# A change to a kernel

A Trainium2 kernel in raw Bass for eight cores. Each change is traced through the code before it is run; then its result is given, and at the end why.

## The inputs

From the reference program:

~~~python
D_MODEL = 1024
BATCH = 32
SEQ = 2048
DEPTH = 1
CHUNK = 64
EXPAND = 2
E_TOTAL = EXPAND * D_MODEL
E_POOL = E_TOTAL // 2
E_CONV = E_TOTAL // 2
POOL_WINDOWS = (2, 4, 8, 16)
N_POOL_GROUPS = len(POOL_WINDOWS)
POOL_GROUP = E_POOL // N_POOL_GROUPS
CONV_K = 3
N_BRANCHES = 2
RMS_EPS = 1e-6
IN_SPLITS = (E_POOL, E_POOL,
             E_CONV, E_CONV, E_CONV, E_CONV,
             D_MODEL, D_MODEL)
IN_WIDTH = sum(IN_SPLITS)
kernel_name = "hybrid_pool_shortconv_gated_merge_adaln"
def setup_inputs(seed: int = 0) -> dict:
    key = jax.random.key(seed)
    ks = jax.random.split(key, 16)
    f32 = jnp.float32
    nrm = lambda k, shape, sc: jax.random.normal(k, shape, f32) * sc
    return {
        "x": nrm(ks[0], (BATCH, SEQ, D_MODEL), 1.0),
        "c": nrm(ks[1], (BATCH, D_MODEL), 1.0),
        "ada_w": nrm(ks[2], (DEPTH, D_MODEL, 3 * D_MODEL), 0.2 * D_MODEL ** -0.5),
        "ada_b": nrm(ks[3], (DEPTH, 3 * D_MODEL), 0.02),
        "norm_g": 1.0 + nrm(ks[4], (DEPTH, D_MODEL), 0.05),
        "w_in": nrm(ks[5], (DEPTH, D_MODEL, IN_WIDTH), D_MODEL ** -0.5),
        "b_in": nrm(ks[6], (DEPTH, IN_WIDTH), 0.02),
        "pool_w": nrm(ks[7], (DEPTH, N_POOL_GROUPS, POOL_GROUP, POOL_GROUP), POOL_GROUP ** -0.5),
        "pool_scale": 1.0 + nrm(ks[8], (DEPTH, E_POOL), 0.1),
        "conv_w": nrm(ks[9], (DEPTH, CONV_K, E_CONV), CONV_K ** -0.5),
        "conv_b": nrm(ks[10], (DEPTH, E_CONV), 0.02),
        "w_out_a": nrm(ks[11], (DEPTH, E_POOL, D_MODEL), E_POOL ** -0.5),
        "w_out_b": nrm(ks[12], (DEPTH, E_CONV, D_MODEL), E_CONV ** -0.5),
        "w_o": nrm(ks[13], (DEPTH, D_MODEL, D_MODEL), D_MODEL ** -0.5),
        "final_g": 1.0 + nrm(ks[14], (D_MODEL,), 0.05),
    }
~~~

## The kernel

This version passes the check below. Parts that the changes do not touch are left out, as marked.

~~~python
import itertools
import numpy as np
from contextlib import ExitStack
import concourse.bass as bass
import concourse.mybir as mybir
from concourse.bass_utils import run_bass_kernel_spmd
F32 = mybir.dt.float32
BF16 = mybir.dt.bfloat16
F16 = mybir.dt.float16
I32 = mybir.dt.int32
AF = mybir.ActivationFunctionType
ALU = mybir.AluOpType
D = 1024
SEQ = 2048
NCORES = 8
TP = 1024
# ... lines 17 to 20 left out
FP = 2
# ... lines 22 to 25 left out
    def __init__(self, sem, keys, by=1):
        self.sem = sem
        self.by = by
        self.at = {key: (i + 1) * by for i, key in enumerate(keys)}
# ... lines 30 to 56 left out
        for n, (side, g) in enumerate(pool_steps(p)):
# ... lines 58 to 70 left out
    return key[0] in "zo" and not (key[0] == "z" and key[1] == 0 and key[2] < 8)
# ... lines 72 to 80 left out
        self.before = {key: keys[i - size] if i >= size else None for i, key in enumerate(keys)}
    def of(self, s):
        return [key for key in self.keys if self.slot[key] == s]
# ... lines 84 to 90 stand in the diff
    return ("WXY"[r], n)
def set_chunks(name):
    kind, j = name
    return {"A": (2 * j, 2 * j + 1), "B": (8 + 2 * j, 9 + 2 * j), "X": (24 + j, 32 + j),
# ... lines 95 to 101 stand in the diff
    return [weight_of(k) for k in keys if k[1] == 0]
def build_nc(nseq):
    NT = nseq * SEQ
    NPASS = NT // TP
    LAST = NPASS - 1
    order = weight_order()
    place = {w: n for n, w in enumerate(order)}
    rec_of, home = {}, {}
# ... lines 110 to 114 left out
    dt_in = lambda n, sh: nc.dram_tensor(n, sh, F32, kind="ExternalInput").ap()
    x_d = dt_in("x", [NT, D])
    xt_d = dt_in("xT", [8, 128, NT])
# ... lines 118 to 127 left out
    rec_d = nc.dram_tensor("rec", [40, 128, 4096], F16, kind="Internal").ap()
# ... lines 129 to 131 left out
    with ExitStack() as st:
        sbt = lambda n, sh, dt: st.enter_context(nc.sbuf_tensor("sb_" + n, sh, dt))
        pst = lambda n, sh, dt: st.enter_context(nc.psum_tensor("ps_" + n, sh, dt))
        def signal(name, keys, by=1):
            return Signal(st.enter_context(nc.semaphore(name)), keys, by)
        hT = [sbt("hT%d" % i, [128, 8, TP], F16) for i in range(2)]
        ya = sbt("ya", [128, 8, TP], F16)
        yb = sbt("yb", [128, 8, TP], F16)
        mg = sbt("mg", [128, 8, TP], BF16)
# ... lines 141 to 148 left out
        Asc = sbt("Asc", [128, 8, nseq], F32)
# ... lines 150 to 152 left out
        invc = sbt("invc", [128, 16], F32)
# ... lines 154 to 156 left out
        nwt = sbt("nwt", [128, 64], F32)
# ... lines 158 to 161 left out
        XT = sbt("xt", [128, 1024], F32)
        TB = sbt("tb", [128, 1024], F32)
        G = [sbt("g%d" % i, [128, 1024], F32) for i in range(2)]
# ... lines 165 to 167 left out
        V = [sbt("v_%d" % i, [128, TP + 2], F32) for i in range(2)]
# ... lines 169 to 174 left out
        wset_flat = [wreg[:, s * 3584:(s + 1) * 3584] for s in range(4)]
# ... lines 176 to 184 left out
        tst = [sreg[:, i * 2048:(i + 1) * 2048] for i in range(3)]
# ... lines 186 to 192 stand in the diff
        XNB = [rb[:, i * 512:(i + 1) * 512].bitcast(F16) for i in range(2)]
        pw = fgbc[:].bitcast(F16).rearrange("p (g k n) -> p g k n", g=4, k=2)
        wv_t = mg[:].bitcast(F16)
        stage = [XT, TB, T1[0], T1[1], T2[0], T2[1], T3[0], T3[1]]
# ... lines 197 to 220 left out
        def seq_of(p):
            return (p * TP) // SEQ
        def new_seq(p):
            return p > 0 and seq_of(p) != seq_of(p - 1)
        prods = products(FP)
        zr = Ring(prods, NZ, 2)
        stream = [k for k in prods if uses_weights(k)]
# ... lines 228 to 232 left out
        def keeps(n):
            p, w = stream[n][1], weight_of(stream[n])
            return p == 1 if w in late else p == 0
# ... lines 236 to 247 left out
        fast = [(p, i) for p in range(FP, NPASS) for i in range(40)]
        passes = range(FP, NPASS)
# ... lines 250 to 254 left out
        groups = [(p, g) for p in range(NPASS) for side, g in pool_steps(p) if side == "A"]
# ... lines 256 to 258 left out
        plain = [(p, t) for p, t in tiles if p < LAST or t < 6]
# ... lines 260 to 266 stand in the diff
        half_done = signal("half_done", (6, 7))
# ... lines 268 to 281 left out
        p7_done = signal("p7_done", fast)
        p4_done = signal("p4_done", fast)
        p3_done = signal("p3_done", fast)
        o_keys = [(p, side, q) for p in passes for q in range(4) for side in "ab"]
        halves = [(p, t, h) for p in range(FP - 1, LAST) for t in range(8) for h in range(2)]
        half_tail = signal("half_tail", halves)
# ... lines 288 to 290 left out
        c1_read = signal("c1_read", [k for k in fast if SETS[k[1]][0] not in "ab"])
        gate_out = signal("gate_out", [(p, g) for p in passes for g in range(4)])
        sig_out = signal("sig_out", [(p, j) for p in passes for j in range(8)])
        c22_out = signal("c22_out", fast)
        c12_out = signal("c12_out", fast)
        v_out = signal("v_out", convs1)
        b_out = signal("b_out", convs1)
        o_read = signal("o_read", o_keys)
        o_out = signal("o_out", o_keys)
        half_read = signal("half_read", halves)
        s_out = signal("s_out", [(p, i) for p in passes for i in (3, 1, 2, 4)])
# ... lines 302 to 308 stand in the diff
        cast_a = signal("cast_a", [("w", 0), ("w", 1)] + [(m, 1) for m in range(7)] + [(7, 0), (7, 1)])
        tap2_out = signal("tap2_out", convs)
        h_out = signal("h_out", nexts)
        st_sq = signal("st_sq", nexts)
        y_sq = signal("y_sq", plain)
# ... lines 314 to 327 left out
        wo_out = signal("wo_out", [(b, k) for b in range(nseq) for k in range(8)])
# ... lines 329 to 336 left out
        dma = lambda name, keys: signal("d_" + name, keys, 16)
# ... lines 338 to 346 stand in the diff
            fill_keys[10 + i] = ["adaw"] + [("wo", b, k) for b in range(nseq) for k in range(8) if k % 6 == i]
        fill = [dma("fill%d" % h, fill_keys[h]) for h in range(16)]
# ... lines 349 to 362 left out
        gb_in = dma("gb", range(nseq))
# ... lines 364 to 369 stand in the diff
        stored = [dma("st%d" % i, [k for k in plain if tile_slot(*k) == i]) for i in range(6)]
# ... lines 371 to 393 left out
            return rows_in[tile_slot(p, t)]
# ... lines 395 to 401 stand in the diff
            return fill[7 + made.index(name) % 3](name)
        def sums_at(name):
# ... lines 404 to 411 stand in the diff
            return (Z[2][:, 0:512], Z[2][:, 512:1024], Z[3][:, 0:512])[(i + p - FP + 1) % 3]
        def ago(p, i, n):
            if i >= n:
                return (p, i - n)
            return (p - 1, i + 40 - n) if p > FP else None
# ... lines 417 to 432 left out
        def closing(t, n):
            at = 32 + 12 * (t - 6) + n
# ... lines 435 to 459 left out
        def tensor(e):
# ... lines 461 to 596 left out
            def tail_half(p, t, h):
                if (t, h) != (0, 0):
                    e.wait_ge(*half_read((p, t - 1 + h, 1 - h)))
                else:
                    e.wait_ge(*mg_out((p, 7)))
                    e.wait_ge(*wo_out((seq_of(p), 7)))
# ... lines 603 to 609 left out
                ins.then_inc(half_tail.sem, 1)
            lo, hi = slice(0, 512), slice(512, 1024)
            def source(p, i):
                kind = SETS[i][0]
                a, sums = {"a": (ya, SY["a"]), "b": (yb, SY["b"])}.get(kind, (hT[p % 2], SH))
                return {"11": a[:, 0:4, lo], "12": a[:, 4:8, lo], "22": a[:, 4:8, hi], "S1": a[:, 0:4, hi],
                        "S2": sums[2], "S3": sums[3], "S4": sums[4]}
# ... lines 617 to 623 stand in the diff
                if ago(p, i, 2):
                    e.wait_ge(*first_read(ago(p, i, 2)))
                else:
# ... lines 627 to 633 stand in the diff
                product(pair_of(i)[:, hi], wset[slots_of[p, i]], 1, source(p, i)["11"], True).then_inc(p1_done.sem, 1)
# ... lines 635 to 640 stand in the diff
            def p5(p, i):
                if ago(p, i, 3):
                    e.wait_ge(*c12_out(ago(p, i, 3)))
# ... lines 644 to 646 left out
                product(side_bank(p, i), wset[slots_of[p, i]], 3, source(p, i)["S1"], True)
            def p7(p, i):
                e.wait_ge(*sq_out((p, i)))
# ... lines 650 to 655 stand in the diff
                e.wait_ge(*c22_out((p, i)))
                product(side_bank(p, i), wset[slots_of[p, i]], 0, source(p, i)["S4"], False).then_inc(p3_done.sem, 1)
# ... lines 658 to 677 left out
                    p7(p, i)
# ... lines 679 to 685 stand in the diff
                    for key in conv_keys(0, 1):
# ... lines 687 to 690 left out
                else:
                    e.wait_ge(*h_out((p, 7)))
# ... lines 693 to 746 left out
        def scalar(e):
# ... lines 748 to 758 left out
            def conv(p, j):
# ... lines 760 to 767 left out
                e.activation(out=T1[q][:], in_=z_of(kc)[:], func=AF.Identity, bias=c_bin(24 + j),
                             scale=1.0).then_inc(read_sem(kc), 1)
# ... lines 770 to 775 left out
                e.activation(out=T2[q][:], in_=z_of(kg)[:], func=AF.Silu, bias=c_bin(40 + j),
                             scale=1.0).then_inc(read_sem(kg), 1)
# ... lines 778 to 788 left out
            def pool_value(p, g):
                for ci in range(2):
                    key = ("z", p, 2 * g + ci)
                    e.wait_ge(*ready(key))
                    at = chans.index((p, 2 * g + ci))
                    if at >= 2:
                        e.wait_ge(*ya_out(chans[at - 2]))
                    e.activation(out=U[ci][:, 16:TP + 16], in_=z_of(key)[:], func=AF.Identity,
                                 bias=bfold[:, 2 * g + ci:2 * g + ci + 1], scale=1.0).then_inc(read_sem(key), 1)
            def pool_gate(p, g):
                for oi in range(2):
# ... lines 800 to 805 left out
                    e.activation(out=T1[tr.slot[use]][:], in_=z_of(key)[:], func=AF.Silu, bias=c_bin(8 + c),
                                 scale=1.0).then_inc(read_sem(key), 1)
# ... lines 808 to 810 left out
            def square_tile(p, t):
# ... lines 812 to 819 left out
                square(tile_of(p, t), 0, 1024, nwt[:, 16 + 8 * q:17 + 8 * q], y_sq, (p, t), XT if p >= FP - 1 else junk)
            def shift_next(p, k):
                b = seq_of(p)
                e.wait_ge(*xf_out((p, k)))
# ... lines 824 to 830 stand in the diff
                q, last = tr.slot[use], tr.before[use]
                keys = merge_keys(p, j)
                for zk, ok in ((keys[0], keys[1]), (keys[2], keys[3])):
# ... lines 834 to 842 left out
                    e.activation(out=(T1 if side_a else T2)[q][:], in_=z_of(key)[:], func=AF.Sigmoid,
                                 bias=c_bin(key[2]), scale=1.0).then_inc(read_sem(key), 1)
# ... lines 845 to 903 left out
            def part_out(p, i, c0, c1, of):
                kind, j = SETS[i]
                src, dst = pair_of(i)[:, 512:1024], second(p, i)[:, c0:c1]
                if kind in "ab":
                    e.activation(out=dst, in_=src, func=AF.Copy, scale=1.0 / Y_SCALE[kind]).then_inc(of.sem, 1)
                else:
                    b = bfold[:, 2 * j + 1:2 * j + 2] if kind == "A" else c_bin(set_chunks(SETS[i])[1])
                    e.activation(out=dst, in_=src, func=AF.Identity, bias=b, scale=1.0).then_inc(of.sem, 1)
# ... lines 912 to 914 left out
            def sq(p, i):
                kind, j = SETS[i]
# ... lines 917 to 923 stand in the diff
                    e.wait_ge(*(taps_out((p, j - 2, 0)) if j >= 2 else mg_out((p - 1, 6 + j))))
# ... lines 925 to 931 stand in the diff
                    e.wait_ge(*(o_out((p, "a", j - 1)) if j else st_sem(p - 1, 5)((p - 1, 5))))
                elif kind == "b":
                    e.wait_ge(*(o_out((p, "b", j - 1)) if j else ya_out((p, 7))))
                elif j >= 3:
# ... lines 936 to 940 left out
            def sr(p, i):
                e.wait_ge(*p7_done((p, i)))
                part_out(p, i, 512, 1024, sr_out)
            def c1(p, i):
                kind, j = SETS[i]
                if kind in "ab":
                    return
                dst, func, bias = first(i)
# ... lines 949 to 955 stand in the diff
# ... lines 956 to 959 left out
                e.activation(out=dst, in_=pair_of(i)[:], func=func, bias=bias, scale=1.0).then_inc(c1_read.sem, 1)
# ... lines 961 to 964 left out
            def gate(p, g):
                e.wait_ge(*c12_out((p, 6 * g + 3)))
                e.activation(out=G[1][:], in_=G[1][:], func=AF.Silu).then_inc(gate_out.sem, 1)
            def merge_gate(p, i):
                t = second(p, i)
                e.wait_ge(*c12_out((p, i)))
                e.activation(out=t[:], in_=t[:], func=AF.Sigmoid).then_inc(sig_out.sem, 1)
            def fast_pass(p):
                for i in range(40):
                    n, r = divmod(i, 3)
                    if ago(p, i, 1):
                        sr(*ago(p, i, 1))
# ... lines 977 to 982 stand in the diff
                    if ago(p, i, 2) and SETS[ago(p, i, 2)[1]][0] == "M":
                        merge_gate(*ago(p, i, 2))
                    if 0 < i <= 24 and r == 0:
# ... lines 986 to 992 stand in the diff
                    if i in NEXT_AT and p < LAST:
                        shift_next(p + 1, NEXT_AT[i])
            for p in passes:
                fast_pass(p)
            sr(LAST, 39)
            merge_gate(LAST, 38)
            def square_piece(t, n, c0, c1):
                e.wait_ge(*p_add((t, n)))
                square(tile_of(LAST, t), c0, c1, closing(t, n), p_sq, (t, n), XT)
# ... lines 1002 to 1005 left out
            e.activation(out=nwt[:, 60:61], in_=invc[:, 0:1], func=AF.Sqrt)
# ... lines 1007 to 1017 left out
            e.activation(out=tile_of(LAST, 7)[:, 0:512], in_=T1[0][:, 0:512], func=AF.Copy,
                         scale=closing(7, root_col["y"])).then_inc(p_out_a.sem, 1)
            e.wait_ge(*p_out_a((7, 0)))
            e.dma_start(out=y_d[NT - 128:NT, 0:512], in_=tile_of(LAST, 7)[:, 0:512]).then_inc(end_stored.sem, 16)
        def vector(e):
            def form(name, k1, k2):
                at = made.index(name)
                o = sums_at(name)
                if at >= 3:
                    e.wait_ge(*t_kept(made[at - 3]))
                if 24 <= at < 27:
                    e.wait_ge(*(ya_out((1, 6 + at - 24)) if at < 26 else st_sq((2, 7))))
                if name[0] == "A":
                    e.wait_ge(*evicted(("fold", name[1], 0)))
                    e.wait_ge(*evicted(("fold", name[1], 1)))
                    c1, c2 = [hT[1][:, 2 * name[1] + i, :] for i in range(2)]
                else:
                    e.wait_ge(*w_in(wn[k1]))
                    e.wait_ge(*w_in(wn[k2]))
                    c1, c2 = w_flat(wn[k1]), w_flat(wn[k2])
                e.tensor_tensor(out=o[:, 0:512], in0=c2[:, 0:512], in1=c1[:, 0:512], op=ALU.subtract).then_inc(t_out.sem, 1)
                e.tensor_tensor(out=o[:, 1024:1536], in0=c2[:, 512:1024], in1=c2[:, 0:512],
                                op=ALU.subtract).then_inc(t_out.sem, 1)
                e.wait_ge(*t_out((name, 1)))
                e.tensor_tensor(out=o[:, 512:1024], in0=c2[:, 512:1024], in1=o[:, 0:512],
                                op=ALU.subtract).then_inc(t_out.sem, 1)
                e.wait_ge(*t_out((name, 3)))
                e.tensor_tensor(out=o[:, 1536:2048], in0=c1[:, 512:1024], in1=o[:, 512:1024],
                                op=ALU.subtract).then_inc(t_out.sem, 1)
# ... lines 1047 to 1052 left out
            def conv(p, j, chains):
                q = tr.slot["conv", p, j]
                kc, kv, kg, kb = conv_keys(p, j)
                v, t3 = V[q], T3[q]
# ... lines 1057 to 1097 left out
            def pool_value(p, g):
                for ci in range(2):
                    c = 2 * g + ci
                    u = U[ci]
                    at = chans.index((p, c))
# ... lines 1103 to 1110 left out
            def chain_steps(p, g, ci):
# ... lines 1112 to 1116 left out
                at = chans.index((p, c))
# ... lines 1118 to 1164 left out
            def merge(p, j):
# ... lines 1166 to 1182 left out
                                               op0=ALU.mult, op1=ALU.mult).then_inc(read_sem(kb), 1)
# ... lines 1184 to 1198 stand in the diff
                e.wait_ge(*wo_there(b, k))
                e.tensor_tensor(out=wo[:, k, :], in0=wo[:, k, :], in1=gbc1 if b else gbc0, op=ALU.mult).then_inc(wo_out.sem, 1)
# ... lines 1201 to 1206 left out
            def var_tile(p, t):
                s = nwt[:, 16 + 8 * (t % 2):17 + 8 * (t % 2)]
                e.wait_ge(*y_sq((p, t)))
# ... lines 1210 to 1283 left out
            def three_sums(a, sums, of):
                a11, a21, a22 = a[:, 0:4, 0:512], a[:, 0:4, 512:1024], a[:, 4:8, 512:1024]
                e.tensor_tensor(out=sums[3], in0=a11, in1=a21, op=ALU.subtract).then_inc(of(3)[0], 1)
# ... lines 1287 to 1289 left out
                e.tensor_tensor(out=sums[2], in0=a21, in1=a11, op=ALU.subtract).then_inc(of(2)[0], 1)
# ... lines 1291 to 1297 stand in the diff
                    e.wait_ge(*t_kept(("Y", 7)))
                    e.wait_ge(*y_sq((p - 2, 7)))
                    e.wait_ge(*wo_out((0, 7)))
# ... lines 1301 to 1307 stand in the diff
                if side == "a":
# ... lines 1309 to 1311 left out
                three_sums(ya if side == "a" else yb, SY[side], lambda n: sy_out((p, side, n)))
            def y_sum4(p, side):
                y = ya if side == "a" else yb
                e.wait_ge(*sy_out((p, side, 2)))
                e.tensor_tensor(out=SY[side][4], in0=y[:, 4:8, 0:512], in1=SY[side][2],
                                op=ALU.subtract).then_inc(sy_out.sem, 1)
# ... lines 1318 to 1322 left out
            def gate():
# ... lines 1324 to 1326 left out
                e.tensor_tensor(out=XF[1][:, 0:512].bitcast(BF16)[0:nseq, :], in0=z_of(key)[0:nseq, :],
                                in1=XF[0][0:nseq, :], op=ALU.add).then_inc(read_sem(key), 1)
# ... lines 1329 to 1379 left out
            def c12(p, i):
                e.wait_ge(*p3_done((p, i)))
                complete(p, i, second(p, i)[:, 0:512], c12_out)
            def o_first(p, i):
                side, q = SETS[i]
                t = T1[0] if side == "a" else T2m[2 * q % 3]
                e.wait_ge(*(c1_read((p, 24 + 4 * q)) if side == "a" else sig_out((p, 2 * q))))
                e.wait_ge(*p4_done((p, i)))
                e.scalar_tensor_tensor(out=t[:], in0=pair_of(i)[:], scalar=1.0 / Y_SCALE[side], in1=t[:], op0=ALU.mult,
                                       op1=ALU.mult).then_inc(o_read.sem, 1)
# ... lines 1390 to 1400 stand in the diff
                if two and SETS[two[1]][0] in "ab":
                    o_second(*two)
                    if SETS[two[1]][0] == "b":
                        merged(two[0], 2 * SETS[two[1]][1] + 1)
                if one and SETS[one[1]][0] in "ab":
                    o_first(*one)
                    if SETS[one[1]][0] == "b":
                        merged(one[0], 2 * SETS[one[1]][1])
            def add_half(p, t, h):
                d = tile_of(p, t)[:, h * 512:(h + 1) * 512]
                e.wait_ge(*xn_sem(p, t)((p, t)))
                e.wait_ge(*half_tail((p, t, h)))
                e.tensor_tensor(out=d, in0=Z[3][:, 512:1024], in1=d, op=ALU.add).then_inc(half_read.sem, 1)
            def fast_pass(p):
                def v_mult(n):
# ... lines 1416 to 1421 left out
                    e.wait_ge(*c12_out((p, 3 * n + 1)))
                    e.wait_ge(*c1_read((p, 3 * n + 1)))
# ... lines 1424 to 1432 left out
                def b_mult(n):
                    e.wait_ge(*taps_out((p, n, 0)))
                    e.wait_ge(*c12_out((p, 3 * n + 2)))
                    e.tensor_tensor(out=T1[n % 2][:], in0=T1[n % 2][:], in1=TB[:], op=ALU.mult).then_inc(b_out.sem, 1)
                def b_branch(n):
                    e.wait_ge(*b_out((p, n)))
                    e.wait_ge(*c1_read((p, 3 * n + 2)))
                    e.scalar_tensor_tensor(out=yb[:, n, :], in0=T1[n % 2][:], scalar=Y_SCALE["b"], in1=T2[n % 2][:],
                                           op0=ALU.mult, op1=ALU.mult).then_inc(yb_out.sem, 1)
# ... lines 1442 to 1448 stand in the diff
                    else:
                        e.memset(u[:, 0:16], 0.0).then_inc(halo_u.sem, 1)
                        e.wait_ge(*(c22_out if ci else c1_read)((p, 6 * g)))
# ... lines 1452 to 1457 left out
                def a_branch(g, oi):
                    c = 2 * g + oi
                    e.wait_ge(*res_out((p, c, 0 if p % 2 else 2)))
                    e.wait_ge(*(gate_out((p, g)) if oi else c1_read((p, 6 * g + 3))))
# ... lines 1462 to 1472 left out
                for n in range(9):
# ... lines 1474 to 1478 left out
                    if n > 0:
                        v_mult(n - 1)
                        if 1 < n < 8:
# ... lines 1482 to 1489 stand in the diff
                        add_half(p - 1, 0, 1)
# ... lines 1491 to 1515 left out
                tap(7, 0)
# ... lines 1517 to 1535 stand in the diff
                    h_sums(p + 1)
            for p in passes:
# ... lines 1538 to 1543 stand in the diff
            o_second(LAST, 39)
# ... lines 1545 to 1609 left out
        def gpsimd(e):
# ... lines 1611 to 1646 left out
            def root_tile(p, t):
                s = nwt[:, 16 + 8 * (t % 2):17 + 8 * (t % 2)]
# ... lines 1649 to 1654 stand in the diff
            e.memset(mhalf[:], -0.5).then_inc(const_out.sem, 1)
            e.memset(ident[:], 0.0).then_inc(const_out.sem, 1)
            e.wait_ge(*const_out("zero"))
            e.affine_select(out=ident[:], in_=ident[:], pattern=[[-1, 128]], compare_op=ALU.not_equal, fill=1.0,
# ... lines 1659 to 1689 left out
            for p in passes:
                for n in range(1, 8):
# ... lines 1692 to 1698 stand in the diff
            def load_w(n):
                if n >= len(stream) or from_input(n):
                    return
                w = weight_of(stream[n])
                e.wait_ge(*ready(stream[n - NSLOT]))
# ... lines 1704 to 1716 left out
            def load_rows(p, t):
# ... lines 1718 to 1732 left out
                elif p > FP:
                    e.wait_ge(*(st_sq((p, t - 1)) if t else st_sq((p - 1, 7))))
                    if p > FP + 1 or t > 1:
                        e.wait_ge(*(y_sq((p - 2, t - 2)) if t > 1 else y_sq((p - 3, 7))))
                elif t >= 2:
# ... lines 1738 to 1745 stand in the diff
                at = xf_slot(p, k)
                before = [n for n in nexts[0:nexts.index((p, k))] if xf_slot(*n) == at]
                if before:
# ... lines 1749 to 1755 stand in the diff
                e.wait_ge(*rs_kept(p))
                e.wait_ge(*chain_end(p - 1))
                e.dma_start(out=rb[:, 0:1024], in_=rs_d[p:p + 1, :].to_broadcast([128, 1024])).then_inc(rb_in.sem, 16)
# ... lines 1759 to 1761 left out
            def load_tile(p, t):
# ... lines 1763 to 1767 left out
                elif p == LAST and t >= 2:
                    e.wait_ge(*p3_done((LAST - 1, 38)))
# ... lines 1770 to 1781 left out
            def keep_wo(k):
# ... lines 1783 to 1785 left out
                e.dma_start(out=wob_d[k], in_=wo[:, k, :]).then_inc(fill[10 + k % 6].sem, 16)
            def load_wo(b, k):
                if k == 0:
                    e.wait_ge(*half_tail((b * (SEQ // TP) - 1, 7, 1)))
                    for i in range(8):
                        e.wait_ge(*wo_there(0, i))
                if k >= 6:
                    e.wait_ge(*wo_out((b, k - 6)))
                e.dma_start(out=wo[:, k, :], in_=wob_d[k]).then_inc(fill[10 + k % 6].sem, 16)
            def store_sums(name):
                e.wait_ge(*t_out((name, 4)))
                e.dma_start(out=rec_d[rec_of[name]][:, 2048:4096], in_=sums_at(name)).then_inc(
                    fill[7 + made.index(name) % 3].sem, 16)
            def keep_folded(g):
                store_sums(("A", g))
                store_sums(("B", g))
                e.wait_ge(*evicted(("fold", g, 0)))
                e.wait_ge(*evicted(("fold", g, 1)))
# ... lines 1804 to 1810 stand in the diff
                    for c in set_chunks(name):
                        n = kept_in[name[0] if name[0] in "ab" else "z", c]
                        e.wait_ge(*kept[n % NSLOT](n))
            def load_set(p, i):
                s = slots_of[p, i]
                if p == FP and i < 4:
                    low, high = 7168 * s, 7168 * (s + 1)
                    for k in range(NSLOT):
                        if 2048 * k < high and 2048 * (k + 1) > low:
                            n = max(m for m in range(len(stream)) if m % NSLOT == k)
                            e.wait_ge(*ready(stream[n]))
# ... lines 1822 to 1827 left out
                    if high > 24576:
# ... lines 1829 to 1837 stand in the diff
                elif i + 2 < 40:
                    load_set(p, i + 2)
                elif p < LAST:
                    load_set(p + 1, i - 38)
            def fast_pass(p):
                for i in range(24):
# ... lines 1844 to 1849 left out
                    if r == 2:
                        if 2 <= n < 7:
                            load_tile(p - 1, n + 1)
# ... lines 1853 to 1871 stand in the diff
                    if i in (35, 36):
                        load_tile(p, i - 35)
                    if i == 37 and p + 2 <= LAST:
# ... lines 1875 to 1881 stand in the diff
            for n in range(4):
                e.dma_start(out=wst[n], in_=ws_d[place[weight_of(stream[n])]]).then_inc(w_copy[n].sem, 16)
            for h in range(16):
                e.dma_start(out=astage[h], in_=adaw_d[h // 2][h % 2]).then_inc(fill[h].sem, 16)
            for p in range(FP):
# ... lines 1887 to 1925 left out
                for j in range(8):
# ... lines 1927 to 1945 left out
                    if p == 0 and j == 7:
# ... lines 1947 to 1955 stand in the diff
# ... lines 1956 to 1977 left out
def _host_layout(inputs, nseq, ncores, order):
# ... lines 1979 to 1989 left out
    adaw = np.ascontiguousarray(ada_w[:, 0:2048].reshape(8, 128, 2, 8, 128).transpose(3, 2, 1, 0, 4))
    adaw = adaw.reshape(8, 2, 128, 1024)
# ... lines 1992 to 2024 left out
~~~

## The check

Each version is built for the chip and then run in the instruction-level simulator with its race detector on. The run must end, and the outputs must be finite and agree with the reference within bounds. A version can fail by a data race, a semaphore race, a deadlock, NaN or inf, wrong values, a read of memory that it has not written, or a refusal by the build. The simulator fills memory that was never written with NaN and refuses most reads of bytes that still belong to an earlier tile.

## Change 1, to the kernel above

~~~diff
--- before.py
+++ after.py
@@ -84,7 +84,7 @@
 def set_name(i):
     if i >= 24:
         q, r = divmod(i - 24, 4)
-        return (("M", 2 * q), ("a", q), ("M", 2 * q + 1), ("b", q))[r]
+        return (("M", 2 * q), ("M", 2 * q + 1), ("a", q), ("b", q))[r]
     n, r = divmod(i, 3)
     if r == 0:
         return ("AB"[n % 2], n // 2)
@@ -95,7 +95,8 @@
             "Y": (40 + j, 16 + j), "M": (48 + j, 56 + j), "a": (2 * j, 2 * j + 1), "b": (2 * j, 2 * j + 1)}[kind]
 SETS = [set_name(i) for i in range(40)]
 Y_SCALE = {"a": 0.0625, "b": 0.015625}
-NEXT_AT = {27: 0, 29: 1, 30: 2, 32: 3, 33: 4, 35: 5, 36: 6, 38: 7}
+NEXT_AT = {28: 0, 29: 1, 31: 2, 32: 3, 34: 4, 35: 5, 37: 6, 38: 7}
+AT_NEXT = {k: i for i, k in NEXT_AT.items()}
 NEXT_OLD = ({2: (0, 1), 3: (2,), 4: (3, 4), 5: (5,), 6: (6, 7)}, {0: (0,), 1: (1,), 2: (2,), 3: (3,), 4: (4,), 5: (5,), 6: (6, 7)})
 def weight_order():
     keys = [k for k in products(1) if uses_weights(k) and k[0] in "zo"]
@@ -186,7 +187,7 @@
         tst_m = [b[:, 0:1024].bitcast(F16) for b in (U[0], U[1], TB)]
         junk = sreg[:, 6144:7168].bitcast(BF16)
         gbc0 = sreg[:, 7168:8192].bitcast(BF16)
-        gbc1 = XT[:, 0:512].bitcast(BF16)
+        gbc1 = mg[:, 5, :]
         XTs = [XT, TB]
         XF = G
         rb = SB
@@ -260,7 +261,9 @@
         seqs = list(range(nseq))
         nexts = [(p, k) for p in range(1, NPASS) for k in range(8)]
         def xf_slot(p, k):
-            return k % 2 if p <= FP else 0
+            return k % 2
+        def xf_of(p, k):
+            return G[k % 2][:] if p <= FP or k % 2 == 0 else mg[:, 6:8, :].rearrange("p k n -> p (k n)").bitcast(F32)
         z_done = [signal("z_done%d" % s, zr.of(s) + [k for k in closing_z if closing_at[k] == s]) for s in range(NZ)]
         z_read = [signal("z_read%d" % s, zr.of(s) + [k for k in closing_z if closing_at[k] == s]) for s in range(NZ)]
         ada_done = signal("ada_done", range(8))
@@ -302,7 +305,7 @@
         sy_out = signal("sy_out", [(p, side, i) for p in passes for side in "ab" for i in (3, 1, 2, 4)])
         made = [n for g in (3, 2, 1, 0) for n in (("A", g), ("B", g))]
         made += [("XY"[i], j) for j in range(8) for i in range(2)]
-        made += [n for j in range(8) for n in [("M", j)] + ([("a", j // 2), ("b", j // 2)] if j % 2 == 0 else [])]
+        made += [("M", j) for j in range(8)]
         t_out = signal("t_out", [(name, i) for name in made for i in (1, 2, 3, 4)])
         xs_sq = signal("xs_sq", range(8))
         sc_out = signal("sc_out", ["silu"])
@@ -338,9 +341,15 @@
         cv_in = dma("cv", ["in"])
         ct_in = dma("ct", ["in"])
         slots_of = {k: (3, 0, 1, 2)[k[1] % 4] for k in fast}
+        branch_sets = [(FP, i) for i in range(40) if SETS[i][0] in "ab"]
         fill_keys = {h: ["adaw"] for h in range(16)}
         for s in range(4):
-            fill_keys[s] = ["adaw"] + [k for k in fast if slots_of[k] == s]
+            fill_keys[s] = ["adaw"]
+            for k in fast:
+                if slots_of[k] == s:
+                    fill_keys[s] += [k, k + ("B12",)] if k in branch_sets else [k]
+        for i in range(2):
+            fill_keys[4 + i] = ["adaw"] + branch_sets[i::2]
         for i in range(3):
             fill_keys[7 + i] = ["adaw"] + [name for n, name in enumerate(made) if n % 3 == i]
         for i in range(6):
@@ -364,6 +373,7 @@
         wo_in = [dma("wo%d" % k, ["in"]) for k in range(8)]
         xt_in = [dma("xt%d" % i, [k for k in nexts if (k[1] % 6 if k[0] == 1 else k[1] % 2 if k[0] <= FP else 0) == i])
                  for i in range(2)]
+        ws_out = signal("ws_out", [k + (n,) for k in branch_sets for n in (1, 3, 2, 4)])
         rs_kept = dma("rs", range(1, NPASS))
         rb_in = dma("rb", range(1, NPASS))
         xf_in = [dma("xf%d" % i, [k for k in nexts if xf_slot(*k) == i]) for i in range(2)]
@@ -395,7 +405,9 @@
         def st_sem(p, t):
             return stored[tile_slot(p, t)]
         def set_in(key):
-            return fill[slots_of[key]](key)
+            return fill[slots_of[key]](key + ("B12",) if key in branch_sets else key)
+        def sums_kept(key):
+            return fill[4 + branch_sets.index(key) % 2](key)
         def wo_there(b, k):
             return fill[10 + k % 6](("wo", b, k))
         def t_kept(name):
@@ -404,8 +416,7 @@
             return (tst_m if made.index(name) >= 24 else tst)[made.index(name) % 3]
         def taken(n):
             w = weight_of(stream[n])
-            formed = keeps(n) if w[0] == "z" else stream[n][1] == 1
-            return t_out((home[w][0], 4)) if formed and w[0] != "f" else None
+            return t_out((home[w][0], 4)) if w[0] == "z" and keeps(n) else None
         def pair_of(i):
             return Z[i % 2]
         def side_bank(p, i):
@@ -617,7 +628,7 @@
             def sum_made(p, i, n):
                 if i == 0:
                     e.wait_ge(*s_out((p, n)))
-                elif i in (25, 27):
+                elif i in (26, 27):
                     e.wait_ge(*sy_out((p, SETS[i][0], n)))
             def p1(p, i):
                 e.wait_ge(*set_in((p, i)))
@@ -627,7 +638,7 @@
                     e.wait_ge(*evicted(zr.of(i)[-1]))
                 if i == 0:
                     e.wait_ge(*h_out((p, 7)))
-                elif i == 25:
+                elif i == 26:
                     e.wait_ge(*ya_out((p, 7)))
                 elif i == 27:
                     e.wait_ge(*yb_out((p, 7)))
@@ -635,6 +646,8 @@
             def p6(p, i):
                 e.wait_ge(*s1_out((p, i)))
                 sum_made(p, i, 2)
+                if (p, i) in branch_sets:
+                    e.wait_ge(*ws_out((p, i, 2)))
                 product(pair_of(i)[:, hi], wset[slots_of[p, i]], 4, source(p, i)["S2"], False).then_inc(p6_done.sem, 1)
             def p2(p, i):
                 product(pair_of(i)[:, lo], wset[slots_of[p, i]], 2, source(p, i)["12"], False)
@@ -650,6 +663,8 @@
                 product(pair_of(i)[:, hi], wset[slots_of[p, i]], 5, source(p, i)["S3"], False).then_inc(p7_done.sem, 1)
             def p4(p, i):
                 e.wait_ge(*sr_out((p, i)))
+                if (p, i) in branch_sets:
+                    e.wait_ge(*ws_out((p, i, 4)))
                 product(pair_of(i)[:, hi], wset[slots_of[p, i]], 6, source(p, i)["22"], False).then_inc(p4_done.sem, 1)
             def p3(p, i):
                 sum_made(p, i, 4)
@@ -679,7 +694,7 @@
             def closing_free(t):
                 if t >= 4:
                     return evicted(("tail", LAST, t - 4))
-                return (c1_read((LAST, 38)), c12_out((LAST, 38)), o_read((LAST, "b", 3)), c12_out((LAST, 39)))[t]
+                return (o_read((LAST, "a", 3)), c12_out((LAST, 38)), o_read((LAST, "b", 3)), c12_out((LAST, 39)))[t]
             opening()
             for p in range(FP):
                 if p == 0:
@@ -824,7 +839,7 @@
                 if p == 1:
                     e.wait_ge(*fold_kept[k // 2](1))
                     e.wait_ge(*t_out((("A", k // 2), 4)))
-                e.activation(out=hT[p % 2][:, k, :], in_=XF[xf_slot(p, k)][:], func=AF.Identity, scale=1.0,
+                e.activation(out=hT[p % 2][:, k, :], in_=xf_of(p, k), func=AF.Identity, scale=1.0,
                              bias=mod[:, k, b:b + 1]).then_inc(h_out.sem, 1)
             def merge(p, j):
                 use = ("merge", p, j)
@@ -917,7 +932,7 @@
                 if kind == "A":
                     e.wait_ge(*ya_out(chans[chans.index((p, 2 * j + 1)) - 2]))
                     if p == FP and j == 0:
-                        e.wait_ge(*t_kept(made[37]))
+                        e.wait_ge(*t_kept(made[31]))
                 elif kind == "B":
                     e.wait_ge(*(ya_out((p, 2 * j - 1)) if j else h_out((p, 7))))
                 elif kind == "X":
@@ -925,7 +940,7 @@
                 elif kind == "Y":
                     if (p, j) == (FP, 0):
                         e.wait_ge(*st_sq((p, 7)))
-                        e.wait_ge(*t_kept(made[38]))
+                        e.wait_ge(*t_kept(made[29]))
                     else:
                         e.wait_ge(*(b_out((p, j - 1)) if j else b_out((p - 1, 7))))
                 elif kind == "a":
@@ -949,7 +964,7 @@
                 if kind == "A":
                     e.wait_ge(*ya_out(chans[chans.index((p, 2 * j)) - 2]))
                     if p == FP and j == 0:
-                        e.wait_ge(*t_kept(made[39]))
+                        e.wait_ge(*t_kept(made[30]))
                 elif kind == "B":
                     e.wait_ge(*(ya_out((p, 2 * j - 2)) if j else h_out((p, 6))))
                 elif kind in "XY":
@@ -977,6 +992,8 @@
                     s1(p, i)
                     if i < 24 and r == 1 and p < LAST:
                         square_next(p + 1, n)
+                    if i == 25:
+                        e.activation(out=nwt[:, 61:62], in_=invc[:, 0:1], func=AF.Sigmoid)
                     if ago(p, i, 1):
                         c1(*ago(p, i, 1))
                     sq(p, i)
@@ -986,7 +1003,7 @@
                         tap2(p, n - 1)
                     if i < 24 and r == 1 and n > 0:
                         square_tile(p - 1, n - 1)
-                    if i == 24:
+                    if i == 26:
                         square_tile(p - 1, 7)
                     if i < 24 and r == 2 and n % 2 == 1:
                         gate(p, n // 2)
@@ -1184,15 +1201,12 @@
                 e.wait_ge(*evicted(ka))
                 e.wait_ge(*evicted(kb))
                 e.tensor_tensor(out=mg[:, j, :], in0=V[q][:, 0:TP], in1=T2[q][:], op=ALU.add).then_inc(mg_out.sem, 1)
-                if p == 1 and j % 2 == 0:
-                    for side in "ab":
-                        form((side, j // 2), ("o", 1, side, j), ("o", 1, side, j + 1))
             def scale_next(p, k):
                 b = seq_of(p)
-                xf = XF[xf_slot(p, k)]
+                xf = xf_of(p, k)
                 e.wait_ge(*xf_in[xf_slot(p, k)]((p, k)))
                 e.wait_ge(*rb_in(p))
-                e.scalar_tensor_tensor(out=xf[:], in0=xf[:], scalar=Asc[:, k, b:b + 1], in1=rb[:, 0:1024],
+                e.scalar_tensor_tensor(out=xf, in0=xf, scalar=Asc[:, k, b:b + 1], in1=rb[:, 0:1024],
                                        op0=ALU.mult, op1=ALU.mult).then_inc(xf_out.sem, 1)
             def scale_wo(b, k):
                 e.wait_ge(*gb_in(b))
@@ -1291,7 +1305,7 @@
             def h_sums(p):
                 e.wait_ge(*h_out((p, 7)))
                 if p > FP:
-                    e.wait_ge(*p7_done((p - 1, 38)))
+                    e.wait_ge(*p7_done((p - 1, 37)))
                 else:
                     e.wait_ge(*t_kept(("Y", 6)))
                     e.wait_ge(*t_kept(("X", 7)))
@@ -1301,7 +1315,7 @@
                 three_sums(hT[p % 2], SH, lambda n: s_out((p, n)))
             def h_sum4(p):
                 if p > FP:
-                    e.wait_ge(*p3_done((p - 1, 38)))
+                    e.wait_ge(*p3_done((p - 1, 37)))
                 e.wait_ge(*s_out((p, 2)))
                 e.tensor_tensor(out=SH[4], in0=hT[p % 2][:, 4:8, 0:512], in1=SH[2], op=ALU.subtract).then_inc(s_out.sem, 1)
             def y_sums(p, side):
@@ -1390,11 +1404,15 @@
             def o_second(p, i):
                 side, q = SETS[i]
                 t = T1[1] if side == "a" else T2m[(2 * q + 1) % 3]
-                e.wait_ge(*(c1_read((p, 26 + 4 * q)) if side == "a" else sig_out((p, 2 * q + 1))))
+                e.wait_ge(*(c1_read((p, 25 + 4 * q)) if side == "a" else sig_out((p, 2 * q + 1))))
                 e.wait_ge(*c12_out((p, i)))
                 e.tensor_tensor(out=t[:], in0=second(p, i)[:, 0:1024], in1=t[:], op=ALU.mult).then_inc(o_out.sem, 1)
             def merged(p, j):
                 e.wait_ge(*(o_out if j % 2 else o_read)((p, "b", j // 2)))
+                if j == 5 and new_seq(p):
+                    e.wait_ge(*wo_out((seq_of(p), 7)))
+                if j >= 6 and p < LAST:
+                    e.wait_ge(*h_out((p + 1, 7)))
                 e.tensor_tensor(out=mg[:, j, :], in0=T1[j % 2][:], in1=T2m[j % 3][:], op=ALU.add).then_inc(mg_out.sem, 1)
             def branches(p, i):
                 one, two = ago(p, i, 1), ago(p, i, 2)
@@ -1442,7 +1460,7 @@
                 def halo(g, ci):
                     c, u = 2 * g + ci, U[ci]
                     if p == FP and g == 0:
-                        e.wait_ge(*t_kept(made[(39, 37)[ci]]))
+                        e.wait_ge(*t_kept(made[(30, 31)[ci]]))
                     e.wait_ge(*ya_out(chans[chans.index((p, c)) - 2]))
                     if p % 2 == 1:
                         e.tensor_copy(out=u[:, 0:16], in_=Uh[:, c, :]).then_inc(halo_u.sem, 1)
@@ -1482,8 +1500,8 @@
                             norm_tile(p - 1, n - 2)
                         some(chains, 1)
                     else:
+                        branches(p, 0)
                         h_sum4(p)
-                        branches(p, 0)
                     if n == 8:
                         break
                     if n == 1:
@@ -1517,19 +1535,21 @@
                 b_mult(7)
                 b_branch(7)
                 for i in range(26, 40):
+                    if i == 28:
+                        y_sum4(p, "b")
+                    if p < LAST and i in NEXT_AT:
+                        scale_next(p + 1, NEXT_AT[i])
                     complete_ago(i)
                     branches(p, i)
                     if i == 26:
-                        y_sum4(p, "a")
                         y_sums(p, "b")
                     if i == 27:
-                        y_sum4(p, "b")
+                        y_sum4(p, "a")
+                    if i == 29:
                         norm_tile(p - 1, 6)
                         var_tile(p - 1, 7)
-                    if i == 28:
+                    if i == 31:
                         norm_tile(p - 1, 7)
-                    if p < LAST and i in NEXT_AT:
-                        scale_next(p + 1, NEXT_AT[i])
                     if new_seq(p) and 28 <= i < 36:
                         scale_wo(seq_of(p), i - 28)
                 if p < LAST:
@@ -1538,6 +1558,7 @@
                 fast_pass(p)
             c22(LAST, 39)
             c12(LAST, 38)
+            o_second(LAST, 38)
             o_first(LAST, 39)
             merged(LAST, 6)
             c12(LAST, 39)
@@ -1649,6 +1670,16 @@
                 e.wait_ge(*y_var((p, t)))
                 e.tensor_tensor(out=nwt[:, 17 + 8 * (t % 2):18 + 8 * (t % 2)], in0=s, in1=mhalf[:, 0:1],
                                 op=ALU.pow).then_inc(y_rs.sem, 1)
+            def form_branch_sums(p, i):
+                w = wset_flat[slots_of[p, i]]
+                b22, b11, b21, t1, t2, t3, t4 = [w[:, m * 512:(m + 1) * 512] for m in range(7)]
+                e.wait_ge(*set_in((p, i)))
+                e.tensor_tensor(out=t1, in0=t4, in1=b11, op=ALU.subtract).then_inc(ws_out.sem, 1)
+                e.tensor_tensor(out=t3, in0=b22, in1=t4, op=ALU.subtract).then_inc(ws_out.sem, 1)
+                e.wait_ge(*ws_out((p, i, 1)))
+                e.tensor_tensor(out=t2, in0=b22, in1=t1, op=ALU.subtract).then_inc(ws_out.sem, 1)
+                e.wait_ge(*ws_out((p, i, 2)))
+                e.tensor_tensor(out=t4, in0=b21, in1=t2, op=ALU.subtract).then_inc(ws_out.sem, 1)
             def root_row(p):
                 e.wait_ge(*st_var(p))
                 e.tensor_tensor(out=stat[:, 2, :], in0=stat[:, p % 2, :], in1=mhalf[:], op=ALU.pow).then_inc(st_rs.sem, 1)
@@ -1692,7 +1723,14 @@
                     root_tile(p - 1, n - 1)
                 if p < LAST:
                     root_row(p + 1)
-                root_tile(p - 1, 7)
+                if p == FP:
+                    for q in range(4):
+                        form_branch_sums(p, 26 + 4 * q)
+                        form_branch_sums(p, 27 + 4 * q)
+                        if q == 0:
+                            root_tile(p - 1, 7)
+                else:
+                    root_tile(p - 1, 7)
             for t in range(6):
                 root_tile(LAST, t)
         def sync(e):
@@ -1738,8 +1776,6 @@
                     e.wait_ge(*st_sq((p, t - 2)))
                 else:
                     e.wait_ge(*st_sq((p - 1, 7)))
-                if t == 0 and p - 2 >= FP and new_seq(p - 2):
-                    e.wait_ge(*wo_out((seq_of(p - 2), 7)))
                 src = x_d[p * TP:(p + 1) * TP, :].rearrange("(q t) d -> t q d", t=8)[t]
                 e.dma_start(out=stat_tile(p, t)[:], in_=src).then_inc(xt_sem(p, t).sem, 16)
             def load_columns(p, k):
@@ -1749,7 +1785,9 @@
                     e.wait_ge(*h_out(before[-1]))
                 if p > FP and k == 0:
                     e.wait_ge(*ya_out((p - 1, 6)))
-                e.dma_start(out=XF[at][:], in_=xt_d[k][:, p * TP:(p + 1) * TP]).then_inc(xf_in[at].sem, 16)
+                if p > FP and k == 1:
+                    e.wait_ge(*half_tail((p - 2, 7, 1)))
+                e.dma_start(out=xf_of(p, k), in_=xt_d[k][:, p * TP:(p + 1) * TP]).then_inc(xf_in[at].sem, 16)
             def spread_rows(p):
                 e.wait_ge(*st_rs(p))
                 e.dma_start(out=rs_d[p].rearrange("(q t) -> q t", t=8), in_=stat[:, 2, :]).then_inc(rs_kept.sem, 16)
@@ -1804,7 +1842,8 @@
                 for i in range(2):
                     e.dma_start(out=kept_place(("f", 2 * g + i)), in_=hT[1][:, 2 * g + i, :]).then_inc(fold_kept[g].sem, 16)
             def kept_all(name):
-                e.wait_ge(*t_kept(name))
+                if name[0] not in "ab":
+                    e.wait_ge(*t_kept(name))
                 if name[0] == "A":
                     e.wait_ge(*fold_kept[name[1]](1))
                 else:
@@ -1829,9 +1868,21 @@
                         e.wait_ge(*st_sem(0, 7)((0, 7)))
                 else:
                     e.wait_ge(*p3_done(ago(p, i, 4)))
+                if ago(p, i, 4) in branch_sets:
+                    e.wait_ge(*sums_kept(ago(p, i, 4)))
                 if p == FP:
                     kept_all(SETS[i])
+                if (p, i) in branch_sets:
+                    e.dma_start(out=wset_flat[s][:, 0:1536], in_=rec_d[i][:, 512:2048]).then_inc(fill[s].sem, 16)
+                    e.dma_start(out=wset_flat[s][:, 3072:3584], in_=rec_d[i][:, 0:512]).then_inc(fill[s].sem, 16)
+                    return
+                if (FP, i) in branch_sets:
+                    e.wait_ge(*sums_kept((FP, i)))
                 e.dma_start(out=wset_flat[s], in_=rec_d[i][:, 512:4096]).then_inc(fill[s].sem, 16)
+            def keep_sums(p, i):
+                e.wait_ge(*ws_out((p, i, 4)))
+                e.dma_start(out=rec_d[i][:, 2048:4096],
+                            in_=wset_flat[slots_of[p, i]][:, 1536:3584]).then_inc(fill[4 + branch_sets.index((p, i)) % 2].sem, 16)
             def load_ahead(p, i):
                 if (p, i) == (FP, 0):
                     load_set(p, 2)
@@ -1853,19 +1904,22 @@
                         if n < 7 and p < LAST:
                             load_rows(p + 1, n + 1)
                 for i in range(24, 40):
-                    if p < LAST and i - 1 in NEXT_AT and NEXT_AT[i - 1] < 7:
-                        load_columns(p + 1, NEXT_AT[i - 1] + 1)
+                    if p < LAST and i - 1 in NEXT_AT and NEXT_AT[i - 1] < 6:
+                        load_columns(p + 1, NEXT_AT[i - 1] + 2)
                     load_ahead(p, i)
+                    if (p, i) in branch_sets:
+                        keep_sums(p, i)
                     if i == 24 and p < LAST:
                         load_columns(p + 1, 0)
                         spread_rows(p + 1)
+                        load_columns(p + 1, 1)
                     if i == 25 and new_seq(p):
                         load_gate_row(seq_of(p))
                     if new_seq(p) and 26 <= i < 34:
                         load_wo(seq_of(p), i - 26)
-                    if i == 28:
+                    if i == 30:
                         store_tile(p - 1, 6)
-                    if i == 29:
+                    if i == 32:
                         store_tile(p - 1, 7)
                     if p == LAST and 29 <= i < 35:
                         load_tile(p, i - 27)
@@ -1875,7 +1929,7 @@
                         load_rows(p + 2, 0)
             def load_gate_row(b):
                 if b > 0:
-                    e.wait_ge(*y_sq((b * (SEQ // TP) - 1, 7)))
+                    e.wait_ge(*half_tail((b * (SEQ // TP) - 1, 7, 1)))
                 e.dma_start(out=gbc1 if b else gbc0, in_=gd_d[b:b + 1, :].to_broadcast([128, 1024])).then_inc(gb_in.sem, 16)
             for t in range(8):
                 e.dma_start(out=stage[t][:], in_=x_d[t * 128:(t + 1) * 128, :]).then_inc(rows_in[t].sem, 16)
@@ -1947,9 +2001,6 @@
                         load_rows(2, 1)
                     if p == 1:
                         store_sums(("M", j))
-                        if j % 2 == 0:
-                            store_sums(("a", j // 2))
-                            store_sums(("b", j // 2))
                     if p == 1 and j == 5:
                         load_set(FP, 0)
             for p in passes:
~~~

### Trace

1. Hunks, in order.
- `set_name`: per q the sets become M 2q (24+4q), M 2q+1 (25+4q), a (26+4q), b (27+4q). `NEXT_AT` is rescheduled.
- `gbc1` moves from XT to `mg[:, 5, :]`. `xf_slot`/`xf_of` give odd k of later passes `mg[:, 6:8]`.
- `made` loses the a/b names. `fill_keys`, `ws_out`, `set_in` and `sums_kept` change for sets 26, 27, 30, 31 and so on in pass FP.
- Tensor: waits for 26/27, `ws_out` waits in p6 and p4, `closing_free`.
- Scalar: `xf_of`, renumbered `made` indices, a Sigmoid into `nwt[:, 61:62]`, `square_tile(p - 1, 7)` at 26.
- GpSimd: `form_branch_sums`. Sync: `load_set` in two pieces, `keep_sums`, columns two ahead, gate row, stores.

2. Branch sums: is the arithmetic the old one? `form` gave c2lo−c1lo, c2hi−t1, c2hi−c2lo and c1hi−t2, stored as t1, t2, t3, t4. The set holds rec columns 512:4096 as b22, b11, b21, t1..t4, so rec 0:512 is B12, loaded into the t4 place (3072:3584). New: t1 = B12−b11, t3 = b22−B12, t2 = b22−t1, t4 = b21−t2. These match. t4 is overwritten after `ws_out((p, i, 2))`, the third count in key order 1, 3, 2, 4, so both readers of B12 are done. SBUF operands on GpSimd are legal.

3. Semaphores of these sets. Two DMAs add 32 on `fill[s]`; `set_in` waits for the second key, so only the full total passes. The next load into the slot waits `p3_done` and `sums_kept` of the set four back. Keeps on fill 4 (a sets) and fill 5 (b sets) are ordered: `load_set(30)` waits the keep of 26 before `keep_sums(30)`. Sync at i=26 loads 28 and then waits `ws_out` of 26; GpSimd needs only set 26, loaded at i=24. This closes.

4. `mg[:, 5]` as gate row. The load waits `half_tail` of the previous pass's last half. `merged(p, 5)` comes at vector i=37 and waits `wo_out((seq, 7))`, whose last `scale_wo` is at i=35. This closes.

5. `mg[:, 6:8]` as XF. The k=1 load waits `half_tail((p - 2, 7, 1))`; the k=3, 5, 7 loads wait `h_out` of the preceding user of that slot. `merged(p, 6)` and `merged(p, 7)` run in the next pass, after `h_out((p + 1, 7))`. Two bf16 rows of 1024 bitcast to 1024 F32. k=7 is loaded at sync i=36 after the shift of k=5 at scalar i=35, ahead of `scale_next` at 38. This closes.

6. `sy_out` and the moved sums. The signal line stands as context: `for side in "ab" for i in (3, 1, 2, 4)`. Its first pass therefore means a3=1, a1=2, a2=3, a4=4, b3=5, b1=6, b2=7, b4=8. `Signal` gives each key its position, and all increments come from the vector engine.
Old order at i=26 was `y_sum4(p, "a")` and then `y_sums(p, "b")`, which matches the keys. New order is `y_sums(p, "b")` at 26, `y_sum4(p, "a")` at 27 and `y_sum4(p, "b")` at 28. The real increments are a3, a1, a2, b3, b1, b2, a4, b4.

7. What follows inside `y_sums(p, "b")` at p=FP? On entry the count is 3. `three_sums` issues sums[3] with an increment, making 4, while key b3 is worth 5. The next lines (1287 to 1289) are left out. Printed facts bound them: `source` takes "S1" from `a[:, 0:4, hi]`, the a21 place itself, so key 1 is the sum written over a21. Then `sums[2]` reads `in0=a21`. That is a same-engine read after write.
The Trainium skill's VectorE page says that the automatic DRAIN after each op does not make such a read safe and that a semaphore between the two removes the stale read. The kernel waits this way elsewhere: `e.wait_ge(*t_out((name, 1)))` in `form`, `e.wait_ge(*sy_out((p, side, 2)))` in `y_sum4`. A wait on `of(1)` for b asks for 6, while the count after b1 is 5; a wait on `of(3)` asks for 5 while the count is 4.

8. Can anything else raise the count? Only `three_sums` and `y_sum4` touch `sy_out`, both on the vector engine, and `y_sum4(p, "a")` is behind the blocked wait. The vector engine then waits on itself at i=26. Tensor p3(26) waits `c22_out((p, 26))`, which vector would give only in a later trip, so the other engines stop behind it.

9. If the unseen lines held no such wait: tensor `sum_made(26, 4)` waits for 4, which b3 would meet instead of a4. `sums[2]` would then read a21 with no wait after the write over it, a race rather than a hang. The in-place a21 makes a wait there much the likelier.

10. End of the last pass. Scalar still has `merge_gate(LAST, 38)` in a line outside every hunk. Set 38 is now ("a", 3), not M 7. It waits `c12_out((LAST, 38))` and writes a Sigmoid in place on `second(LAST, 38)`, while the new `o_second(LAST, 38)` on vector reads that buffer after the same `c12_out`. Nothing printed orders the two, so this is a second fault, a data race, far later than pass FP.

11. Remaining places. `closing_free(0)` reads `o_read((LAST, "a", 3))`, right for bank pair 0 of set 38. `h_sums` uses 37, the last M set. The Sigmoid on `nwt[:, 61:62]` reads `invc`, which the same engine already uses. `load_rows` drops its `wo_out` wait along with XT's role as gate row. These close.

12. Ranking. The `sy_out` order is met first, in pass FP at vector i=26, on every schedule. With the wait that the in-place a21 needs, vector waits for a count that only it could raise, and the run stops. The race on set 38 lies in the last pass and would not be reached. The expected failure is a deadlock; the remaining doubt is between that and a race, should the left-out lines hold no wait.

Verdict before the run: it deadlocks (chance of passing: 3 in 100).

### Result

The version deadlocked.

~~~text
DeadlockException: Deadlock detected!
simulate(): machine quiescent with 5 timeline(s) still parked — deadlock:
  Core 0: DVE waits for an instruction of its own.
  Core 0: DVE is stuck at I-18294 (EventSemaphore, just before kernel.py:1302): sy_out (Sem130) is 4 and must be >= 5. DVE I-18295 (TensorTensor, kernel.py:1302) would add 1, but comes 1 instruction after this wait, on the same engine; 43 more instructions would add to it.
  Core 0: PL is stuck at I-22092 (EventSemaphore, just before kernel.py:1671): y_var (Sem156) is 15 and must be >= 16. DVE I-18342 (TensorScalarPtr, kernel.py:1224) would add 1, but comes 48 instructions after I-18294, where DVE is stuck; 46 more instructions would add to it.
  Core 0: SP is stuck at I-22846 (EventSemaphore, just after kernel.py:1832): p3_done (Sem114) is 26 and must be >= 27. PE I-4602 (Matmult, kernel.py:605) would add 1, but comes 32 instructions after I-4570, where PE is stuck; 213 more instructions would add to it.
  Core 0: PE is stuck at I-4570 (EventSemaphore, just before kernel.py:605): sy_out (Sem130) is 4 and must be >= 7. DVE I-18295 (TensorTensor, kernel.py:1302) would add 1, but comes 1 instruction after I-18294, where DVE is stuck; 43 more instructions would add to it.
  Core 0: ACT is stuck at I-13984 (EventSemaphore, just before kernel.py:923): p6_done (Sem111) is 27 and must be >= 28. PE I-4575 (Matmult, kernel.py:605) would add 1, but comes 5 instructions after I-4570, where PE is stuck; 212 more instructions would add to it.
~~~

## Trying a fix

Steps 6 and 7 found it: DVE waits at `kernel.py:1302` for `sy_out` 5, key b3, while a3, a1, a2, b3 give 4. The key list must follow the new call order, which keeps the moved sums. Step 10's stale `merge_gate(LAST, 38)` must go too.

~~~diff
--- before.py
+++ after.py
@@ -303,5 +303,6 @@
         half_read = signal("half_read", halves)
         s_out = signal("s_out", [(p, i) for p in passes for i in (3, 1, 2, 4)])
-        sy_out = signal("sy_out", [(p, side, i) for p in passes for side in "ab" for i in (3, 1, 2, 4)])
+        sy_out = signal("sy_out", [(p, side, i) for p in passes for side, i in (
+            ("a", 3), ("a", 1), ("a", 2), ("b", 3), ("b", 1), ("b", 2), ("a", 4), ("b", 4))])
         made = [n for g in (3, 2, 1, 0) for n in (("A", g), ("B", g))]
         made += [("XY"[i], j) for j in range(8) for i in range(2)]
@@ -1013,5 +1014,4 @@
                 fast_pass(p)
             sr(LAST, 39)
-            merge_gate(LAST, 38)
             def square_piece(t, n, c0, c1):
                 e.wait_ge(*p_add((t, n)))
~~~

Key b3 becomes 4, b2 6, a4 7 and b4 8, so each wait names the increment really issued and the total stays 8 per pass. Set 37, the last M set, is gated inside the loop at i=39, so `sig_out` still gets its 8 counts. The risk is a buffer hazard in left-out lines of the later passes, or in the branch sums, which the deadlock hid; that risk is moderate. Chance of passing: 76 in 100.

The patched version passed the check.

The run confirms that the deadlock is gone, in the simulator only; the patched version was not run on a chip. Reordering the keys cures the fault and leaves the calls of change 1 in place, so no part of it is given up. The removal of `merge_gate(LAST, 38)` was not tested alone, so step 10's race is not proven.

## Why change 1 failed

The deciding rule is in the code: `Signal` gives each key its position, `self.at = {key: (i + 1) * by for i, key in enumerate(keys)}`, so the keys must stand in the order of the increments. The kernel before the change had the same key line, protected by `y_sum4(p, "a")` running before `y_sums(p, "b")`. A chip would hang too, by the code: DVE waits for an increment that comes later in its own instruction stream.

The trace in hindsight. Steps 6 and 7 decided it. Step 7 inferred the wait inside `y_sums(p, "b")` from left-out lines; the result settles it and closes the alternative of step 9.

Step 8 is false in "Tensor p3(26) waits `c22_out((p, 26))`, which vector would give only in a later trip, so the other engines stop behind it". PE stops earlier, at `sy_out` >= 7 for set 27; p3_done stands at 26, and PE's increment to 27 comes 32 instructions after I-4570.

Step 10's race on set 38 was never reached by a run: the failing version stopped before it, and the patched version no longer has that call. The race rests partly on the left-out `second`.

To carry over. When a change reorders instructions that increment a counting semaphore whose values come from a list of keys, write out the new order of increments for one pass and compare it with that list, even where the list itself is not in the diff.
